# A change to a kernel

A Trainium2 kernel in raw Bass. Each change is traced through the code before it is run; then its result is given, and at the end why.

## The inputs

From the reference program:

~~~python
D_MODEL = 4096
BATCH = 1
SEQ = 256
DEPTH = 1
CHUNK = 64
WINDOW = 128
WIN_CHUNKS = WINDOW // CHUNK
ATTN_HEAD_DIM = 128
ATTN_Q_HEADS = D_MODEL // 256
ATTN_KV_HEADS = ATTN_Q_HEADS // 4
ATTN_WIDTH = ATTN_Q_HEADS * ATTN_HEAD_DIM
KV_WIDTH = ATTN_KV_HEADS * ATTN_HEAD_DIM
HGRN_HEADS = D_MODEL // 256
HGRN_EXPAND = 128
HGRN_HEAD_V = 128
HGRN_WIDTH = HGRN_HEADS * HGRN_EXPAND
HGRN_V_WIDTH = HGRN_HEADS * HGRN_HEAD_V
SPLITS = (ATTN_WIDTH, KV_WIDTH, KV_WIDTH, ATTN_WIDTH,
          HGRN_WIDTH, HGRN_WIDTH, HGRN_V_WIDTH, HGRN_V_WIDTH,
          D_MODEL, D_MODEL)
N_IN = int(sum(SPLITS))
SPLIT_POINTS = tuple(int(p) for p in np.cumsum(SPLITS)[:-1])
EPS = 1e-6
kernel_name = "hybrid_swa_sink_hgrn2_gated_merge"
_drawn_inputs = setup_inputs
def setup_inputs(seed: int = 0) -> dict:
    key = jax.random.key(seed)
    ks = jax.random.split(key, 10)
    f32 = jnp.float32
    x = jax.random.normal(ks[0], (BATCH, SEQ, D_MODEL), f32)
    norm_gain = 1.0 + 0.02 * jax.random.normal(ks[1], (DEPTH, D_MODEL), f32)
    w_in = jax.random.normal(ks[2], (DEPTH, D_MODEL, N_IN), f32) * D_MODEL ** -0.5
    attn_sinks = 0.5 * jax.random.normal(ks[3], (DEPTH, ATTN_Q_HEADS), f32)
    lb_logits = jax.random.normal(ks[4], (DEPTH + 1, HGRN_WIDTH), f32)
    hgrn_norm_gain = 1.0 + 0.02 * jax.random.normal(ks[5], (DEPTH, HGRN_V_WIDTH), f32)
    w_up_attn = jax.random.normal(ks[6], (DEPTH, ATTN_WIDTH, D_MODEL), f32) * ATTN_WIDTH ** -0.5
    w_up_hgrn = jax.random.normal(ks[7], (DEPTH, HGRN_V_WIDTH, D_MODEL), f32) * HGRN_V_WIDTH ** -0.5
    w_out = jax.random.normal(ks[8], (DEPTH, D_MODEL, D_MODEL), f32) * D_MODEL ** -0.5
    final_norm_gain = 1.0 + 0.02 * jax.random.normal(ks[9], (D_MODEL,), f32)
    return {"x": x, "norm_gain": norm_gain, "w_in": w_in, "attn_sinks": attn_sinks,
            "lb_logits": lb_logits, "hgrn_norm_gain": hgrn_norm_gain,
            "w_up_attn": w_up_attn, "w_up_hgrn": w_up_hgrn, "w_out": w_out,
            "final_norm_gain": final_norm_gain}
def setup_inputs(seed=0):
    import zlib
    import numpy as np
    out = dict(_drawn_inputs(seed))
    spreads = {}
    factors = {'norm_gain': 5.871, 'attn_sinks': 8.0, 'hgrn_norm_gain': 8.0, 'final_norm_gain': 2.81}
    for name, (base, spread) in spreads.items():
        noise = np.random.default_rng([zlib.crc32(name.encode()), seed]).standard_normal(out[name].shape)
        drawn = base * np.exp(spread * noise) if base else spread * noise
        out[name] = __import__('jax').numpy.asarray(drawn.astype(out[name].dtype))
    for name, factor in factors.items():
        out[name] = (out[name] * factor).astype(out[name].dtype)
    return out
~~~

## The kernel

This version passes the check below. Parts that the changes do not touch are left out, as marked.

~~~python
from contextlib import ExitStack
import concourse.bass as bass
from concourse import mybir
P = 128
F32 = mybir.dt.float32
F32R = mybir.dt.float32r
ALU = mybir.AluOpType
ACT = mybir.ActivationFunctionType
AX = mybir.AxisListType
AX_X = AX.X
SEQ = 256
TT = SEQ // P
D = 4096
KT = D // P
HD = 128
HEADS = 16
KVH = 4
GH = 4
GROUPS = HEADS // GH
CHUNK = 64
CHUNKS = SEQ // CHUNK
BLK = GH * HD
WID = HEADS * HD
UT = WID // P
NB = D // BLK
# ... lines 26 to 42 left out
T_AM = T_DIAG + P
T_SCAN = T_AM + P + SEEN
T_ID = T_SCAN + SEQ
# ... lines 46 to 53 left out
N_HG = GROUPS * 4 * KT
N_KV = N_HG + 2 * KT
N_AT = N_KV + GROUPS * 2 * KT
# ... lines 57 to 62 stand in the diff
        if isinstance(it, int):
            return (base + per * it + k) // unit
        assert per % unit == 0
        return it * (per // unit) + (base + k) // unit
    return c
def build(nc, x, norm_gain, w_in, attn_sinks, lb_logits, hgrn_norm_gain, w_up_attn, w_up_hgrn,
          w_out, final_norm_gain, tables, out):
    ctx = ExitStack()
    with ctx:
        def sb(name, shape, dt=F32):
            return ctx.enter_context(nc.sbuf_tensor(name, shape, dt))
        def sem(name):
            return ctx.enter_context(nc.semaphore(name))
# ... lines 76 to 84 left out
        k_att = sb("k_att", [P, GH, SEQ])
        v_att = sb("v_att", [P, TT, BLK])
# ... lines 87 to 95 left out
        def at(base, name, shape, dt=F32):
            n = 4
            for s in shape[1:]:
                n *= s
            return nc.alloc_sbuf_tensor_at(name, shape, dt, offset=base), base + n
        a_hi, b1 = at(region_base, "a_hi", [P, UT, SEQ], F32R)
        a_lo, b2 = at(b1, "a_lo", [P, UT, SEQ], F32R)
        b_hi, b3 = at(b2, "b_hi", [P, UT, SEQ], F32R)
        b_lo, _ = at(b3, "b_lo", [P, UT, SEQ], F32R)
        decay, q = at(region_base, "decay", [P, L_X + 1, SEQ])
        lev_m, q = at(q, "lev_m", [P, NL + 1, P])
        at_m, q = at(q, "at_m", [P, TT, P])
        fg, q = at(q, "fg", [P, SEQ])
        kf, q = at(q, "kf", [P, SEQ])
        gl, q = at(q, "gl", [P, SEQ])
        qn, q = at(q, "qn", [P, TT, NEAR])
        cross, q = at(q, "cross", [P, P])
        osq, q = at(q, "osq", [P, TT, HD])
        msq, q = at(q, "msq", [P, 8])
# ... lines 115 to 120 stand in the diff
        lbw, q = at(q, "lbw", [P, 80])
        xr, q = at(region_base, "xr", [P, TT, D])
        fgain, q = at(q, "fgain", [P, D])
        sq_o, q = at(q, "sq_o", [P, BLK])
        proj, _ = at(proj_base, "proj", [P, NB, GH * SEQ])
        sq_x, q = at(proj_base, "sq_x", [P, SQ])
        sq_v, q = at(q, "sq_v", [P, SQ])
        q = proj_base + 4 * 4 * GH * SEQ
        s_sb, q = at(q, "s_sb", [P, P + SEQ])
        p_t, q = at(q, "p_t", [P, 3, P])
        qw, q = at(q, "qw", [P, SEQ])
        aa, q = at(q, "aa", [P, TT, HD])
        mx, q = at(q, "mx", [P, 8])
        negm, q = at(q, "negm", [P, 8])
        rowsum, q = at(q, "rowsum", [P, 8])
        esink, q = at(q, "esink", [P, 8])
        den, q = at(q, "den", [P, 8])
        rden, q = at(q, "rden", [P, 8])
        turn_a, q = at(q, "turn_a", [P, TT, BLK])
        assert q <= proj_base + 4 * NB * GH * SEQ
        sig_b = k_att[:, :, :].rearrange("p h t -> p (h t)").rearrange("p (t n) -> p t n", t=TT)
        y_row = v_att
        acc = ctx.enter_context(nc.psum_tensor("acc", [P, 2, 2 * BLK], F32))
        lev = ctx.enter_context(nc.psum_tensor("lev", [P, 2 * 512], F32))
        mis = ctx.enter_context(nc.psum_tensor("mis", [P, 512], F32))
        outp = ctx.enter_context(nc.psum_tensor("outp", [P, 512], F32))
        w_landed = [sem(f"w_landed{i}") for i in range(RING)]
        hi_ready = sem("hi_ready")
        lo_ready = sem("lo_ready")
        pe_done = sem("pe_done")
        tile0_done = sem("tile0_done")
        ident_in, tab_in, vec_in, sink_in = sem("ident_in"), sem("tab_in"), sem("vec_in"), sem("sink_in")
        x_landed = [sem(f"x_landed{i}") for i in range(len(X_CUTS) - 1)]
        eps_set = sem("eps_set")
        xsq, xsq_v = sem("xsq"), sem("xsq_v")
        xs_sum, xs_root, xs_rs = sem("xs_sum"), sem("xs_root"), sem("xs_rs")
# ... lines 157 to 165 stand in the diff
        ends_used, masked, att_done = sem("ends_used"), sem("masked"), sem("att_done")
        ho_done, osq_done, root_done, rs_done = sem("ho_done"), sem("osq_done"), sem("root_done"), sem("rs_done")
        bb_done, bb_tr, b_hi_done, b_lo_done = sem("bb_done"), sem("bb_tr"), sem("b_hi_done"), sem("b_lo_done")
        qw_done, score_done, s_masked, mx_done, negm_done = sem("qw_done"), sem("score_done"), sem("s_masked"), sem("mx_done"), sem("negm_done")
        unseen_zero = sem("unseen_zero")
# ... lines 171 to 177 stand in the diff
        fs_sum, fs_root, fs_rs, stored = sem("fs_sum"), sem("fs_root"), sem("fs_rs"), sem("stored")
        fin_0, fin_1 = sem("fin_0"), sem("fin_1")
        ident = tab[:, T_ID:T_ID + P]
# ... lines 181 to 187 left out
        def level_scores(t, i):
# ... lines 189 to 191 left out
            elif i in INNER:
                o = lev[:, t * 512 + (i - 1) * half:t * 512 + i * half]
# ... lines 194 to 198 left out
        def near_scores(t):
            return lev[:, (t + 1) * 512 - NEAR:(t + 1) * 512]
        spots = [lev[:, 0:512], lev[:, 512:1024], mis[:, :], outp[:, :]]
        def heads(slot):
            return proj[:, bass.ds(slot, 1), :].rearrange("p one (h t) -> p (one h) t", h=GH)
        def flat(slot):
            return proj[:, bass.ds(slot, 1), :].rearrange("p one n -> p (one n)")
        def rows(slot):
# ... lines 207 to 212 stand in the diff
        @block.sync
        def _(sp):
# ... lines 215 to 219 left out
            def load_steps(n, w, col, steps, first=0):
                with sp.Fori(0, steps // (2 * RING)) as c:
                    for r in range(RING):
                        sp.wait_ge(lo_ready, c * (2 * RING) + n(2 * r - 2 * RING + 2))
                        sp.dma_start(raw[:, r, :, :], w[:, bass.ds(c * (2 * RING) + (first + 2 * r), 2), bass.ds(col, BLK)]
# ... lines 225 to 252 left out
            def load_tail(n, par):
                cols = bass.ds(n * BLK, BLK)
                sp.dma_start(xr[:, :, cols], x_rows[:, :, cols]).then_inc(xr_in[par], 16)
                sp.dma_start(fgain[:, cols], fgain_rows[:, cols]).then_inc(xr_in[par], 16)
# ... lines 257 to 273 left out
        def _(pe):
            def step_r(n, k, par, l_hi, l_lo, kt, last, free, rows_done=None):
# ... lines 276 to 278 left out
                outs = [(acc[:, par, t * BLK:(t + 1) * BLK], slice(t * P, (t + 1) * P)) for t in range(TT)]
# ... lines 280 to 284 left out
                for t, (o, tok) in enumerate(outs):
                    m = nc.tensor.matmul(o, l_hi[:, kt, tok], w_lo[:, s, :], start=False, stop=last)
# ... lines 287 to 299 stand in the diff
                    nc.tensor.matmul(level_scores(t, i), decay[:, i - 1, tok], late_half(decay[:, i - 1, tok], i),
                                     start=True, stop=True)
                nc.tensor.matmul(near_scores(t), kf[:, tok], qn[:, t, :], start=True, stop=True).then_inc(levels_done, 1)
            def hgrn_side(k, hd, slot, b, groups):
                if k == 8:
                    pe.wait_ge(dec_mul, hd(1))
                    nc.tensor.matmul(outp[:, SEQ:SEQ + P], decay[:, L_X, 0:P], decay[:, L_X, P:SEQ],
                                     start=True, stop=True).then_inc(cross_done, 1)
                    for t in range(TT):
                        nc.tensor.matmul(level_scores(t, 0), decay[:, L_END, t * P:(t + 1) * P],
                                         late_half(decay[:, L_G, t * P:(t + 1) * P], 0), start=True, stop=True)
                    levels(0)
                if k == 10:
                    levels(1)
                if k == 20:
                    pe.wait_ge(i_copied, groups)
                    pe.wait_ge(cross_copied, hd(1))
                    pe.wait_ge(att_done, hd(0) * 2 + 2)
                    iv = rows(slot + 2)[:, :, b * HD:(b + 1) * HD]
                    nc.tensor.matmul(outp[:, 0:P], at_m[:, 0, :], iv[:, 0, :], start=True, stop=True)
                    nc.tensor.matmul(outp[:, P:SEQ], at_m[:, 1, :], iv[:, 1, :], start=True, stop=False)
                    m = nc.tensor.matmul(outp[:, P:SEQ], cross[:, :], iv[:, 0, :], start=False, stop=True)
                    m.then_inc(ho_done, 1)
                if k == 28:
                    pe.wait_ge(bb_done, hd(1))
                    for t in range(TT):
                        m = nc.tensor.transpose(mis[:, t * P:(t + 1) * P], bb[:, t, :], ident)
                    m.then_inc(bb_tr, 1)
            def attn_scores(k, hd, g):
                if k == 13:
                    pe.wait_ge(qw_done, hd(1))
                    keys = k_att[:, bass.ds(g, 1), :].rearrange("p one t -> p (one t)")
                    nc.tensor.matmul(lev[:, 0:P], qw[:, 0:P], keys[:, 0:P], start=True, stop=True)
                    nc.tensor.matmul(lev[:, P:P + SEEN], qw[:, P:SEQ], keys[:, SEQ - SEEN:], start=True, stop=True).then_inc(score_done, 1)
            def attn_side(k, hd, g):
                if k == 5:
                    pe.wait_ge(unseen_zero, 1)
                    pe.wait_ge(p_exp, hd(1))
                    for i in range(3):
                        m = nc.tensor.transpose(mis[:, i * P:(i + 1) * P], s_sb[:, i * P:(i + 1) * P], ident)
# ... lines 340 to 346 stand in the diff
                    nc.tensor.matmul(outp[:, P:SEQ], p_t[:, 2, :], vh[:, 1, :], start=False, stop=True).then_inc(pv_done, 1)
                if k == 11:
                    pe.wait_ge(aa_done, hd(1))
                    for t in range(TT):
                        m = nc.tensor.transpose(lev[:, 512 + t * P:512 + (t + 1) * P], aa[:, t, :], ident)
                    m.then_inc(aa_tr, 1)
            pe.wait_ge(vec_in, 48)
            pe.wait_ge(ident_in, 16)
            nc.tensor.transpose(outp[:, 0:80], vrow[0:80, :], ident[0:80, 0:80]).then_inc(vec_tr, 1)
            def input_pair(p):
# ... lines 357 to 361 left out
                for i in range(2):
                    for t in range(TT):
                        kt = 2 * p + i
# ... lines 365 to 372 stand in the diff
                        kk = b * KT + k
# ... lines 374 to 428 stand in the diff
                            attn_scores(k % 16, lambda i, u=k // 16: (GROUPS - 1) * GH + u + 1 + i, GROUPS - 1)
                if side:
# ... lines 431 to 437 left out
            with hinted(pe, NB) as j:
                merge(count(N_AT, N_GATE, j), j, False)
            def project(n, before, first):
                for b in range(2):
                    for k in range(KT):
# ... lines 443 to 450 stand in the diff
        @block.scalar
        def _(act):
            def round_step(n, k, fresh=False):
# ... lines 454 to 457 left out
                nc.scalar.activation(w_hi[:, k % RING, :], raw[:, (k // 2) % RING, k % 2, :], ACT.Copy).then_inc(hi_ready, 1)
            def scaled(rows_sb, par, func):
                for t in range(TT):
                    m = nc.scalar.activation(rows_sb[:, t, :], acc[:, par, t * BLK:(t + 1) * BLK], func, scale=small[:, 8 + t:9 + t])
                return m
            def stage(rows_sb, par, n_end, func):
                act.wait_ge(pe_done, n_end)
                scaled(rows_sb, par, func).then_inc(staged, 1)
            def hgrn_epilogue(b, par, n_end, slot):
                if b == 2:
                    act.wait_ge(pe_done, n_end)
                    scaled(rows(slot + 2), par, ACT.Copy).then_inc(i_copied, 1)
                elif b == 3:
                    act.wait_ge(pe_done, n_end)
# ... lines 472 to 481 stand in the diff
                    nc.scalar.activation(gl[:, :], fg[:, :], ACT.Ln).then_inc(ln_done, 1)
                if k in (28, 30):
# ... lines 484 to 486 left out
            def hgrn_side(k, hd, groups, slot, b):
                if k == 13:
                    act.wait_ge(cross_done, hd(1))
                    nc.scalar.activation(cross[:, :], outp[:, SEQ:SEQ + P], ACT.Copy).then_inc(cross_copied, 1)
                if k == 24:
                    act.wait_ge(ho_done, hd(1))
                    for t in range(TT):
                        m = nc.scalar.activation(osq[:, t, :], outp[:, t * P:(t + 1) * P], ACT.Square, scale=SCALE,
                                                 accum_out=msq[:, t:t + 1])
                    m.then_inc(osq_done, 1)
                    act.wait_ge(osq_done, hd(1))
                    nc.scalar.activation(rs[:, 0:TT], msq[:, 0:TT], ACT.Sqrt, bias=eps_t[:, :]).then_inc(root_done, 1)
                if k == 31:
                    act.wait_ge(bb_tr, hd(1))
                    nc.scalar.activation(b_hi[:, bass.ds(hd(0), 1), :].rearrange("p one t -> p (one t)"), mis[:, 0:SEQ], ACT.Copy,
                                         scale=vec[:, bass.ds(hd(64), 1)]).then_inc(b_hi_done, 1)
            def attn_side(k, hd):
                if k == 5:
                    act.wait_ge(negm_done, hd(1))
                    cuts = (slice(0, P), slice(P + SEQ - SEEN, P + SEQ))
                    for t in range(TT):
                        nc.scalar.activation(s_sb[:, cuts[t]], s_sb[:, cuts[t]], ACT.Exp, bias=negm[:, t:t + 1],
                                             accum_out=rowsum[:, t:t + 1])
                    nc.scalar.activation(esink[:, 0:TT], negm[:, 0:TT], ACT.Exp, bias=sink[:, bass.ds(hd(0), 1)]).then_inc(p_exp, 1)
                if k == 9:
                    act.wait_ge(p_tr, hd(1))
                    nc.scalar.activation(p_t[:, :, :], mis[:, 0:3 * P].rearrange("p (i t) -> p i t", i=3), ACT.Copy).then_inc(pt_copied, 1)
                if k == 15:
                    act.wait_ge(aa_tr, hd(1))
                    nc.scalar.activation(a_hi[:, bass.ds(hd(0), 1), :].rearrange("p one t -> p (one t)"), lev[:, 512:512 + SEQ], ACT.Copy
                                         ).then_inc(a_hi_done, 1)
            def attn_load(k, g, qslot, b):
                if k == 12:
                    nc.scalar.activation(qw[:, :], heads(qslot)[:, b, :], ACT.Copy, scale=SCALE).then_inc(qw_done, 1)
# ... lines 521 to 532 left out
            def input_pair(p):
                act.wait_ge(x_tr, p + 1)
                for i in range(2):
                    kt = 2 * p + i
                    m = nc.scalar.activation(h_hi[:, kt, :], spots[p % 4][:, i * SEQ:(i + 1) * SEQ], ACT.Copy, scale=vec[:, kt:kt + 1])
                m.then_inc(h_hi_done, 1)
# ... lines 539 to 545 stand in the diff
                        if first and b == 0 and k % 2 == 0 and k // 2 + 1 < KT // 2:
                            input_pair(k // 2 + 1)
                        if first and b == 0:
                            if k + 2 < KT:
                                round_step(n, k + 2, fresh=True)
                            if k in SQ_AT:
                                x_squares(SQ_AT.index(k))
                            if k == KT - 2:
                                act.wait_ge(xs_sum, TT)
                                nc.scalar.activation(small[:, 6:8], small[:, 4:6], ACT.Sqrt, scale=1.0 / D, bias=eps_t[:, :]
                                                     ).then_inc(xs_root, 1)
                        else:
                            round_step(n, kk)
                        if first and b == 1 and k == 4:
                            act.wait_ge(sink_in, 16)
# ... lines 561 to 602 stand in the diff
                    elif k >= 16:
# ... lines 604 to 625 stand in the diff
                        else:
# ... lines 627 to 639 stand in the diff
                        if k < 48:
                            attn_load(k % 16, GROUPS - 1, ((GROUPS - 1) % 2) * 2, k // 16 + 1)
                        if k == 7:
                            act.wait_ge(pe_done, n(0))
                            scaled(rows(((GROUPS - 1) % 2) * 2 + 1), 1, ACT.Silu).then_inc(silu_done, 1)
                        attn_side(k % 16, lambda i: h0 + i)
                    if k == KT + 8:
                        act.wait_ge(pe_done, n(KT))
                        scaled(rows(j), 0, ACT.Sigmoid).then_inc(sig_a_done, 1)
                    if k == 2 * KT + 3:
                        act.wait_ge(pe_done, n(2 * KT))
                        scaled(sig_b, 1, ACT.Sigmoid).then_inc(sig_b_done, 1)
            merge(count(N_AT), 0, True)
            with hinted(act, NB) as j:
                merge(count(N_AT, N_GATE, j), j, False)
            def project(n, first, a):
                for b in range(2):
# ... lines 657 to 667 stand in the diff
                for t in range(TT):
                    act.wait_ge(res_done, i * 2 + (t + 1))
# ... lines 670 to 674 left out
            with hinted(act, NB // 2) as m:
                project(count(N_MERGE, 2 * KT, m), False, count(0, 2, m))
            nc.scalar.activation(small[:, 6:7], eps_t[:, :], ACT.Sqrt)
            squares(NB - 1)
# ... lines 679 to 681 left out
            act.wait_ge(gained, NB - 1)
            for i in range(len(FINAL) - 2):
                cols = slice(FINAL[i], FINAL[i + 1])
                nc.scalar.activation(xr[:, 1, cols], xr[:, 1, cols], ACT.Copy, scale=small[:, 5:6]).then_inc(fin_1, 1)
        @block.vector
        def _(dve):
            def rest_step(n, k):
# ... lines 689 to 697 stand in the diff
                    dve.wait_ge(fg_done, hd(1))
                    nc.vector.tensor_scalar(kf[:, :], fg[:, :], -1.0, 1.0, ALU.mult, ALU.add).then_inc(kf_done, 1)
# ... lines 700 to 719 left out
            def hgrn_side(k, hd, z_count, slot, b):
                if k in range(1, 8):
                    qh = heads(slot + 1)[:, b, :]
                    if k in (1, 5):
# ... lines 724 to 730 stand in the diff
                        kv = kf[:, :].rearrange("p (c two m) -> p c two m", two=2, m=m)
                        qv = qh.rearrange("p (c two m) -> p c two m", two=2, m=m)
# ... lines 733 to 766 left out
                if k == 27:
                    dve.wait_ge(rs_done, hd(1))
                    dve.wait_ge(silu_done, z_count)
# ... lines 770 to 778 left out
            def attn_side(k, hd, z_count, zslot, b):
# ... lines 780 to 797 left out
                if k == 12:
                    dve.wait_ge(rden_done, hd(1))
                    dve.wait_ge(pv_done, hd(1))
                    dve.wait_ge(silu_done, z_count)
# ... lines 802 to 848 left out
                    nc.vector.tensor_scalar(oml[:, :], lb[:, :], -1.0, 1.0, ALU.mult, ALU.add).then_inc(lb_ready, 1)
# ... lines 850 to 855 stand in the diff
                            if k + 2 < KT:
# ... lines 857 to 869 left out
                        if not side and b == 1:
                            lower_bound(k)
# ... lines 872 to 879 stand in the diff
                            hgrn_ahead(k, lambda i, b=b: hd(b + 1 + i), g, prev_slot, b + 1)
            hgrn_group(count(0), count(-GH, GH, 0), 0, 0, 4, False)
            with hinted(dve, GROUPS) as g:
                hgrn_group(count(0, 4 * KT, g), count(-GH, GH, g), g, (g % 2) * 4, ((g + 1) % 2) * 4, True)
            last_set = ((GROUPS - 1) % 2) * 4
# ... lines 885 to 892 stand in the diff
            with hinted(dve, GROUPS) as g:
                n = count(N_KV, 2 * KT, g)
                hd = count(-GH, GH, g)
# ... lines 896 to 911 stand in the diff
                        nc.vector.tensor_tensor(flat(j), flat(j), acc[:, 0, :], ALU.mult).then_inc(ya_done, 1)
            def add_b(j, n_end):
# ... lines 914 to 916 left out
                nc.vector.tensor_tensor(sb_flat, sb_flat, acc[:, 1, :], ALU.mult).then_inc(yb_part, 1)
# ... lines 918 to 923 stand in the diff
            def residual(i, par, n_end):
                cols = bass.ds(i * BLK, BLK)
                for t in range(TT):
# ... lines 927 to 930 left out
                    nc.vector.tensor_tensor(xr[:, t, cols], xr[:, t, cols], acc[:, par, t * BLK:(t + 1) * BLK], ALU.add
# ... lines 932 to 937 left out
            def project(n, first, a):
                for b in range(2):
                    for k in range(KT):
                        if first and b == 0 and k in Y_AT:
                            j = Y_AT.index(k)
# ... lines 943 to 951 stand in the diff
                                residual(a(b - 1), (b - 1) % 2, n(b * KT))
# ... lines 953 to 955 left out
            with hinted(dve, NB // 2) as m:
                project(count(N_MERGE, 2 * KT, m), False, count(0, 2, m))
            dve.wait_ge(xr_in[1], (NB // 2) * 32)
            residual(NB - 1, 1, N_MERGE + NB * KT)
            dve.wait_ge(rsq_done, 2 * NB)
# ... lines 961 to 963 left out
            dve.wait_ge(gained, NB - 1)
# ... lines 965 to 976 left out
def constant_tables(np):
# ... lines 978 to 984 left out
    for tile in range(TT):
        first = T_AM + tile * P
# ... lines 987 to 1011 left out
~~~

## The check

Each version is built for the chip and then run in the instruction-level simulator with its race detector on. The run must end, and the outputs must be finite and agree with the reference within bounds. A version can fail by a data race, a semaphore race, a deadlock, NaN or inf, wrong values, a read of memory that it has not written, or a refusal by the build. The simulator fills memory that was never written with NaN and refuses most reads of bytes that still belong to an earlier tile.

## Change 1, to the kernel above

~~~diff
--- before.py
+++ after.py
@@ -57,6 +57,15 @@
 N_GATE = 2 * KT + 2 * UT
 N_MERGE = N_AT + NB * N_GATE
 LEVEL_ARGS = [22, 23, 24, 25, 26]
+SUB = 32
+SUBS = P // SUB
+HG_TURN = {20: [0], 29: [1], 30: [2, 3], 0: [4], 8: [5, 6], 9: [7, 8], 10: [9, 10], 11: [11, 12], 12: [13, 14], 14: [15]}
+QA_FIRST = {14: [0], 16: [1], 18: [2, 3], 20: [4, 5], 21: [6, 7], 22: [8, 9], 23: [10, 11], 24: [12, 13], 25: [14, 15]}
+QA_FROM = 9
+Y_FROM = 4
+HG_STAGE = 16
+HG_FROM = 20
+HG_COPY = 17
 Y_AT = [0, 2] + [GH * (j - 1) for j in range(2, NB)]
 def count(base, per=0, it=0):
     def c(k=0, unit=1):
@@ -115,6 +124,7 @@
         rs, q = at(q, "rs", [P, 8])
         bb, q = at(q, "bb", [P, TT, HD])
         turn_h, q = at(q, "turn_h", [P, TT, BLK])
+        land_h, q = at(q, "land_h", [P, GH, SEQ])
         assert q <= b2
         x_in, q = at(region_base, "x_in", [P, TT, D])
         vrow, q = at(q, "vrow", [80, P])
@@ -157,9 +167,10 @@
         x_tr, h_hi_done, h_lo_done = sem("x_tr"), sem("h_hi_done"), sem("h_lo_done")
         vec_tr, vec_ready = sem("vec_tr"), sem("vec_ready")
         lb_chain, lb_exp, lb_ready = sem("lb_chain"), sem("lb_exp"), sem("lb_ready")
-        sig_f_done = sem("sig_f_done")
-        staged, turned = sem("staged"), sem("turned")
-        silu_done, i_copied, kv_copied, qa_copied = sem("silu_done"), sem("i_copied"), sem("kv_copied"), sem("qa_copied")
+        staged = sem("staged")
+        f_turned, q_turned, k_turned, qa_turned = sem("f_turned"), sem("q_turned"), sem("k_turned"), sem("qa_turned")
+        f_ready, q_ready, qa_ready = sem("f_ready"), sem("q_ready"), sem("qa_ready")
+        silu_done, i_copied, v_copied = sem("silu_done"), sem("i_copied"), sem("v_copied")
         fg_done, kf_done, ln_done, g_done = sem("fg_done"), sem("kf_done"), sem("ln_done"), sem("g_done")
         dec_args, dec_done, dec_mul = sem("dec_args"), sem("dec_done"), sem("dec_mul")
         levels_done, cross_done, cross_copied = sem("levels_done"), sem("cross_done"), sem("cross_copied")
@@ -171,7 +182,7 @@
         p_exp, den_done, rden_done = sem("p_exp"), sem("den_done"), sem("rden_done")
         p_tr, pt_copied, pv_done, aa_done, aa_tr, a_hi_done, a_lo_done = sem("p_tr"), sem("pt_copied"), sem("pv_done"), sem("aa_done"), sem("aa_tr"), sem("a_hi_done"), sem("a_lo_done")
         sig_a_done, sig_b_done, ya_done, yb_part, y_done = sem("sig_a_done"), sem("sig_b_done"), sem("ya_done"), sem("yb_part"), sem("y_done")
-        y_turned, y_back = sem("y_turned"), sem("y_back")
+        y_turned, y_ready = sem("y_turned"), sem("y_ready")
         y_hi_done, y_lo_done = sem("y_hi_done"), sem("y_lo_done")
         xr_in = [sem("xr_in0"), sem("xr_in1")]
         res_done, rsq_done, gained = sem("res_done"), sem("rsq_done"), sem("gained")
@@ -207,6 +218,7 @@
             return proj[:, bass.ds(slot, 1), :].rearrange("p one (t n) -> p (one t) n", t=TT)
         def hinted(engine, end):
             return nc.Fori(1, end, engines=(engine.engine,), hint_back_edge=True)
+        land = heads(NB - 1)
         def x_piece(col):
             return next(i for i in range(len(X_CUTS) - 1) if X_CUTS[i] <= col < X_CUTS[i + 1])
         block = ctx.enter_context(nc.Block())
@@ -287,13 +299,6 @@
                     if last and t == 0 and rows_done is not None:
                         m.then_inc(rows_done, 1)
                 m.then_inc(pe_done, 1)
-            def turn(par, rows_sb, n_staged):
-                pe.wait_ge(staged, n_staged)
-                for t in range(TT):
-                    for c in range(GH):
-                        m = nc.tensor.transpose(acc[:, par, c * SEQ + t * P:c * SEQ + (t + 1) * P],
-                                                rows_sb[:, t, c * P:(c + 1) * P], ident)
-                m.then_inc(turned, 1)
             def levels(t):
                 tok = slice(t * P, (t + 1) * P)
                 for i in INNER:
@@ -340,7 +345,7 @@
                     m.then_inc(p_tr, 1)
                 if k == 8:
                     pe.wait_ge(pt_copied, hd(1))
-                    pe.wait_ge(kv_copied, 2)
+                    pe.wait_ge(v_copied, 1)
                     vh = v_att[:, :, bass.ds(g * HD, HD)]
                     nc.tensor.matmul(outp[:, 0:P], p_t[:, 0, :], vh[:, 0, :], start=True, stop=True)
                     nc.tensor.matmul(outp[:, P:SEQ], p_t[:, 1, :], vh[:, 0, :], start=True, stop=False)
@@ -365,8 +370,8 @@
                         m = nc.tensor.transpose(spots[p % 4][:, (i * TT + t) * P:(i * TT + t + 1) * P],
                                                 x_in[:, t, kt * P:(kt + 1) * P], ident)
                 m.then_inc(x_tr, 1)
-            def hgrn_group(n, g, hd, nt, prev_slot, side):
-                before = [(i_copied, g), (silu_done, g * 2), (sig_f_done, g + 1), (silu_done, g * 2 + 1)]
+            def hgrn_group(n, g, hd, prev_slot, side):
+                before = [(i_copied, g), (silu_done, g), (staged, g * 2 + 1), (staged, g * 2 + 2)]
                 for b in range(4):
                     free = before[b] if side or b >= 2 else None
                     for k in range(KT):
@@ -374,55 +379,42 @@
                         if not side and b == 0 and k % 2 == 0:
                             pe.wait_ge(h_lo_done, k // 2 + 1)
                         step_r(n, kk, b % 2, h_hi, h_lo, k, k == KT - 1, free)
-                        if k == 16 and b in (1, 2):
-                            turn((b - 1) % 2, turn_h, nt(b))
                         if side:
                             hgrn_side(k, lambda i, b=b: hd(b + i), prev_slot, b, g)
                         elif b == 0 and k % 2 == 0 and k // 2 + 3 < KT // 2:
                             input_pair(k // 2 + 3)
             for p in range(3):
                 input_pair(p)
-            hgrn_group(count(0), 0, None, count(0), 4, False)
+            hgrn_group(count(0), 0, None, 4, False)
             with hinted(pe, GROUPS) as g:
-                hgrn_group(count(0, 4 * KT, g), g, count(-GH, GH, g), count(0, 2, g), ((g + 1) % 2) * 4, True)
+                hgrn_group(count(0, 4 * KT, g), g, count(-GH, GH, g), ((g + 1) % 2) * 4, True)
             last_set = ((GROUPS - 1) % 2) * 4
             n = count(N_HG)
-            before = [(i_copied, GROUPS), (silu_done, 2 * GROUPS), (kv_copied, 1), (kv_copied, 2)]
+            before = [(i_copied, GROUPS), (silu_done, GROUPS), (staged, 2 * GROUPS + 1), (v_copied, 1)]
             for b in range(4):
                 for k in range(KT):
                     kk = b * KT + k
                     free = before[b]
                     step_r(n, kk, b % 2, h_hi, h_lo, k, k == KT - 1, free)
-                    if k == 16 and b in (1, 3):
-                        turn((b - 1) % 2, turn_h, 2 * GROUPS + {1: 1, 3: 2}[b])
                     hgrn_side(k, lambda i, b=b: (GROUPS - 1) * GH + b + i, last_set, b, GROUPS)
                     if b == 3 and k >= 16:
+                        if k == 28:
+                            pe.wait_ge(k_turned, 1)
                         attn_scores(k % 16, lambda i: i, 0)
-            def attn_blocks(n, hd, g, nt):
-                before = [(qa_copied, g + 1), (silu_done, g + (2 * GROUPS + 1))]
+            def attn_blocks(n, hd, g):
+                before = [(staged, g + (2 * GROUPS + 2)), (silu_done, g + (GROUPS + 1))]
                 for b in range(2):
                     for k in range(KT):
                         kk = b * KT + k
                         step_r(n, kk, b % 2, h_hi, h_lo, k, k == KT - 1, before[b])
-                        if k == 7 and b == 1:
-                            turn(0, turn_a, nt(1))
                         attn_side(k % 16, lambda i, u=kk // 16: hd(u + i), g)
                         attn_scores(k % 16, lambda i, u=kk // 16: hd(u + 1 + i), g if kk < 48 else g + 1)
             with hinted(pe, GROUPS) as g:
-                attn_blocks(count(N_KV, 2 * KT, g), count(-GH, GH, g), g - 1, count(2 * GROUPS + 1, 1, g))
-            def y_turn(j):
-                pe.wait_ge(y_done, j + 1)
-                for t in range(TT):
-                    for c in range(GH):
-                        m = nc.tensor.transpose(lev[:, c * SEQ + t * P:c * SEQ + (t + 1) * P],
-                                                y_row[:, t, c * P:(c + 1) * P], ident)
-                m.then_inc(y_turned, 1)
+                attn_blocks(count(N_KV, 2 * KT, g), count(-GH, GH, g), g - 1)
             def merge(n, j, side):
-                before = [(qa_copied, GROUPS), (silu_done, 3 * GROUPS)] if side else [(ya_done, j), (yb_part, j)]
+                before = [(staged, 3 * GROUPS + 1), (silu_done, 2 * GROUPS)] if side else [(ya_done, j), (yb_part, j)]
                 for k in range(2 * KT):
                     step_r(n, k, k // KT, h_hi, h_lo, k % KT, k % KT == KT - 1, before[k // KT])
-                    if not side and k == 8:
-                        y_turn(j - 1)
                     if side:
                         attn_side(k % 16, lambda i, u=k // 16: (GROUPS - 1) * GH + u + i, GROUPS - 1)
                         if k < 48:
@@ -443,8 +435,6 @@
                         if first and b == 0 and k % GH == 0:
                             pe.wait_ge(y_lo_done, k // GH + 1)
                         step_r(n, b * KT + k, b, h_hi, h_lo, k, k == KT - 1, before[b], tile0_done)
-                        if first and b == 0 and k == 8:
-                            y_turn(NB - 1)
             project(count(N_MERGE), [(ya_done, NB), (yb_part, NB)], True)
             with hinted(pe, NB // 2) as m:
                 project(count(N_MERGE, 2 * KT, m), [(res_done, m * 4 - 2), (res_done, m * 4)], False)
@@ -472,10 +462,10 @@
                     scaled(rows(slot + 3), par, ACT.Silu).then_inc(silu_done, 1)
                 else:
                     stage(turn_h, par, n_end, ACT.Sigmoid if b == 0 else ACT.Silu)
-            def hgrn_turned(b, par, n_turned, slot):
-                if b < 2:
-                    act.wait_ge(turned, n_turned)
-                    nc.scalar.activation(flat(slot + b), acc[:, par, :], ACT.Copy).then_inc(sig_f_done if b == 0 else silu_done, 1)
+            def hgrn_copy(b, g, slot):
+                act.wait_ge(f_turned if b == 0 else q_turned, g + 1)
+                nc.scalar.activation(flat(slot + b), land_h[:, :, :].rearrange("p h t -> p (h t)"), ACT.Copy
+                                     ).then_inc(f_ready if b == 0 else q_ready, 1)
             def hgrn_ahead(k, hd):
                 if k == 20:
                     act.wait_ge(fg_done, hd(1))
@@ -539,7 +529,7 @@
             input_pair(0)
             round_step(count(0), 0, fresh=True)
             round_step(count(0), 1, fresh=True)
-            def hgrn_group(n, hd, g, nt, slot, prev_slot, side, first=False):
+            def hgrn_group(n, hd, g, slot, prev_slot, side, first=False):
                 for b in range(4):
                     for k in range(KT):
                         kk = b * KT + k
@@ -561,42 +551,36 @@
                             act.wait_ge(xs_rs, 1)
                             act.wait_ge(lb_chain, 2)
                             nc.scalar.activation(lbw[:, 0:32], lbw[:, 0:32], ACT.Exp).then_inc(lb_exp, 1)
-                        if k == 12 and not (first and b == 0):
+                        if k == (HG_STAGE if b in (1, 2) else 12) and not (first and b == 0):
                             pb = (b - 1) % 4
                             hgrn_epilogue(pb, pb % 2, n(b * KT), slot if b else prev_slot)
-                        if k == 21 and not (first and b == 0):
-                            hgrn_turned((b - 1) % 4, (b - 1) % 2, nt(b), slot if b else prev_slot)
+                        if k == HG_COPY and b >= 2:
+                            hgrn_copy(b - 2, g, slot)
                         if side:
                             hgrn_side(k, lambda i, b=b: hd(b + i), g, prev_slot, b)
                         if side or b == 3:
                             hgrn_ahead(k, lambda i, b=b: hd(b + 1 + i))
-            hgrn_group(count(0), count(-GH, GH, 0), 0, count(0), 0, 4, False, first=True)
+            hgrn_group(count(0), count(-GH, GH, 0), 0, 0, 4, False, first=True)
             with hinted(act, GROUPS) as g:
-                hgrn_group(count(0, 4 * KT, g), count(-GH, GH, g), g, count(0, 2, g), (g % 2) * 4, ((g + 1) % 2) * 4, True)
+                hgrn_group(count(0, 4 * KT, g), count(-GH, GH, g), g, (g % 2) * 4, ((g + 1) % 2) * 4, True)
             last_set = ((GROUPS - 1) % 2) * 4
             n = count(N_HG)
             for b in range(4):
                 for k in range(KT):
                     if b == 3 and k == 28:
-                        act.wait_ge(qa_copied, 1)
+                        act.wait_ge(qa_ready, 1)
                     round_step(n, b * KT + k)
+                    if b == 1 and k == HG_STAGE:
+                        stage(turn_h, 0, n(KT), ACT.Copy)
                     if k == 12:
                         if b == 0:
                             hgrn_epilogue(3, 1, n(0), last_set)
-                        elif b == 1:
-                            stage(turn_h, 0, n(KT), ACT.Copy)
                         elif b == 2:
                             act.wait_ge(pe_done, n(2 * KT))
-                            scaled(v_att, 1, ACT.Copy).then_inc(kv_copied, 1)
-                        else:
+                            scaled(v_att, 1, ACT.Copy).then_inc(v_copied, 1)
+                        elif b == 3:
+                            act.wait_ge(k_turned, 1)
                             stage(turn_h, 0, n(3 * KT), ACT.Copy)
-                    if k == 21:
-                        if b == 1:
-                            act.wait_ge(turned, 2 * GROUPS + 1)
-                            nc.scalar.activation(k_att[:, :, :], acc[:, 0, :].rearrange("p (h t) -> p h t", h=GH), ACT.Copy).then_inc(kv_copied, 1)
-                        elif b == 3:
-                            act.wait_ge(turned, 2 * GROUPS + 2)
-                            nc.scalar.activation(flat(0), acc[:, 0, :], ACT.Copy).then_inc(qa_copied, 1)
                     hgrn_side(k, lambda i, b=b: (GROUPS - 1) * GH + b + i, GROUPS, last_set, b)
                     if b < 3:
                         hgrn_ahead(k, lambda i, b=b: (GROUPS - 1) * GH + b + 1 + i)
@@ -604,22 +588,21 @@
                         attn_load(k % 16, 0, 0, 0)
             with hinted(act, GROUPS) as g:
                 n = count(N_KV, 2 * KT, g)
-                nt = count(2 * GROUPS + 1, 1, g)
                 hd = count(-GH, GH, g)
                 for b in range(2):
                     for k in range(KT):
                         kk = b * KT + k
                         if k % 16 == 12:
-                            act.wait_ge(qa_copied, g if kk < 48 else g + 1)
+                            act.wait_ge(qa_ready, g if kk < 48 else g + 1)
                         round_step(n, kk)
                         if k == 7 and b == 0:
                             act.wait_ge(pe_done, n(0))
                             scaled(rows(((g + 1) % 2) * 2 + 1), 1, ACT.Silu).then_inc(silu_done, 1)
                         if k == 7 and b == 1:
                             stage(turn_a, 0, n(KT), ACT.Copy)
-                        if k == 12 and b == 1:
-                            act.wait_ge(turned, nt(1))
-                            nc.scalar.activation(flat((g % 2) * 2), acc[:, 0, :], ACT.Copy).then_inc(qa_copied, 1)
+                        if k == QA_FROM + SUBS * SUBS and b == 1:
+                            act.wait_ge(qa_turned, g)
+                            nc.scalar.activation(flat((g % 2) * 2), flat(NB - 1), ACT.Copy).then_inc(qa_ready, 1)
                         attn_side(k % 16, lambda i, u=kk // 16: hd(u + i))
                         if kk < 48:
                             attn_load(k % 16, g - 1, ((g + 1) % 2) * 2, kk // 16 + 1)
@@ -627,13 +610,13 @@
                             attn_load(k % 16, g, (g % 2) * 2, 0)
             def y_copy(j):
                 act.wait_ge(y_turned, j + 1)
-                nc.scalar.activation(flat(j), lev[:, :], ACT.Copy).then_inc(y_back, 1)
+                nc.scalar.activation(flat(j), flat(NB - 1), ACT.Copy).then_inc(y_ready, 1)
             def merge(n, j, side):
                 for k in range(N_GATE):
                     if side and k == 12:
-                        act.wait_ge(qa_copied, GROUPS)
+                        act.wait_ge(qa_ready, GROUPS)
                     round_step(n, k)
-                    if not side and k == 12:
+                    if not side and k == Y_FROM + SUBS * SUBS + 1:
                         y_copy(j - 1)
                     if side and k < 2 * KT:
                         h0 = (GROUPS - 1) * GH + k // 16
@@ -657,11 +640,9 @@
                     for k in range(KT):
                         if first and b == 0 and k in Y_AT:
                             j = Y_AT.index(k)
-                            act.wait_ge(y_back, j + 1)
+                            act.wait_ge(y_ready, j + 1)
                             nc.scalar.activation(h_hi[:, j * GH:(j + 1) * GH, :], heads(j), ACT.Copy).then_inc(y_hi_done, 1)
                         round_step(n, b * KT + k)
-                        if first and b == 0 and k == 12:
-                            y_copy(NB - 1)
                         if k == 6 and not (first and b == 0):
                             squares(a(b - 1))
             def squares(i):
@@ -689,9 +670,19 @@
                 dve.wait_ge(hi_ready, n(k + 1))
                 nc.vector.tensor_tensor(w_lo[:, k % RING, :], raw[:, (k // 2) % RING, k % 2, :],
                                         w_hi[:, k % RING, :].bitcast(F32), ALU.subtract).then_inc(lo_ready, 1)
+            def turn_part(dst, rows_sb, i):
+                a, q = i // SUBS, i % SUBS
+                src = rows_sb[a * SUB:(a + 1) * SUB].rearrange("p t (h q r) -> p q t h r", h=GH, q=SUBS)[:, q]
+                to = dst[q * SUB:(q + 1) * SUB].rearrange("p h (t a j) -> p a t h j", t=TT, a=SUBS)[:, a]
+                return nc.vector.transpose(to, src)
+            def hgrn_turn(k, dst, done):
+                for i in HG_TURN.get(k, []):
+                    m = turn_part(dst, turn_h, i)
+                    if i == SUBS * SUBS - 1:
+                        m.then_inc(done, 1)
             def hgrn_ahead(k, hd, f_count, slot, b):
                 if k == 18:
-                    dve.wait_ge(sig_f_done, f_count)
+                    dve.wait_ge(f_ready, f_count)
                     dve.wait_ge(lb_ready, 2)
                     f = heads(slot)[:, b, :]
                     nc.vector.tensor_scalar(fg[:, :], f, oml[:, bass.ds(hd(0), 1)], lb[:, bass.ds(hd(0), 1)], ALU.mult, ALU.add).then_inc(fg_done, 1)
@@ -724,7 +715,7 @@
                         dve.wait_ge(dec_done, hd(0) * 2 + (k + 3) // 4)
                     if k == 1:
                         dve.wait_ge(kf_done, hd(1))
-                        dve.wait_ge(silu_done, z_count - 1)
+                        dve.wait_ge(q_ready, z_count)
                     if k in INNER:
                         m = HALVES[k]
                         dv = decay[:, k - 1, :].rearrange("p (c two m) -> p c two m", two=2, m=m)
@@ -850,6 +841,13 @@
             def hgrn_group(n, hd, g, slot, prev_slot, side):
                 for b in range(4):
                     for k in range(KT):
+                        if k == HG_FROM and b == 1:
+                            dve.wait_ge(staged, g * 2 + 1)
+                            if side:
+                                dve.wait_ge(q_ready, g)
+                        if k == HG_FROM and b == 2:
+                            dve.wait_ge(staged, g * 2 + 2)
+                            dve.wait_ge(f_ready, g + 1)
                         if not side and b == 0 and k % 2 == 0 and k // 2 + 1 < KT // 2:
                             input_pair(k // 2 + 1)
                         if not side and b == 0:
@@ -872,8 +870,12 @@
                         if not side and b == 1 and k == 0:
                             dve.wait_ge(h_lo_done, KT // 2)
                             nc.vector.memset(lev_m[:, :, :], 0.0)
+                        if b == 1 and k > HG_STAGE or b == 2 and k < HG_STAGE:
+                            hgrn_turn(k, land_h, f_turned)
+                        if b == 2 and k > HG_STAGE or b == 3 and k < HG_STAGE:
+                            hgrn_turn(k, land_h, q_turned)
                         if side:
-                            hgrn_side(k, lambda i, b=b: hd(b + i), g * 2, prev_slot, b)
+                            hgrn_side(k, lambda i, b=b: hd(b + i), g, prev_slot, b)
                         if b == 3:
                             hgrn_ahead(k, lambda i: hd(GH + i), g + 1, slot, 0)
                         elif side:
@@ -885,8 +887,19 @@
             n = count(N_HG)
             for b in range(4):
                 for k in range(KT):
+                    if k == HG_FROM and b == 1:
+                        dve.wait_ge(staged, 2 * GROUPS + 1)
+                    if k == min(QA_FIRST) and b == 3:
+                        dve.wait_ge(staged, 2 * GROUPS + 2)
                     rest_step(n, b * KT + k)
-                    hgrn_side(k, lambda i, b=b: (GROUPS - 1) * GH + b + i, 2 * GROUPS, last_set, b)
+                    if b == 1 and k > HG_STAGE or b == 2 and k < HG_STAGE:
+                        hgrn_turn(k, k_att, k_turned)
+                    if b == 3:
+                        for i in QA_FIRST.get(k, []):
+                            m = turn_part(heads(0), turn_h, i)
+                            if i == SUBS * SUBS - 1:
+                                m.then_inc(qa_ready, 1)
+                    hgrn_side(k, lambda i, b=b: (GROUPS - 1) * GH + b + i, GROUPS, last_set, b)
                     if b < 3:
                         hgrn_ahead(k, lambda i, b=b: (GROUPS - 1) * GH + b + 1 + i, GROUPS, last_set, b + 1)
             nc.vector.memset(s_sb[:, P:P + SEQ - SEEN], 0.0).then_inc(unseen_zero, 1)
@@ -896,16 +909,27 @@
                 for b in range(2):
                     for k in range(KT):
                         kk = b * KT + k
+                        if b == 1 and k == QA_FROM:
+                            dve.wait_ge(staged, g + (2 * GROUPS + 2))
+                            dve.wait_ge(qa_ready, g)
                         rest_step(n, kk)
-                        attn_side(k % 16, lambda i, u=kk // 16: hd(u + i), g + 2 * GROUPS, ((g + 1) % 2) * 2 + 1, kk // 16)
+                        attn_side(k % 16, lambda i, u=kk // 16: hd(u + i), g + GROUPS, ((g + 1) % 2) * 2 + 1, kk // 16)
+                        if b == 1 and QA_FROM <= k < QA_FROM + SUBS * SUBS:
+                            m = turn_part(land, turn_a, k - QA_FROM)
+                            if k == QA_FROM + SUBS * SUBS - 1:
+                                m.then_inc(qa_turned, 1)
             def merge(n, j, side):
                 for k in range(N_GATE):
+                    if not side and k == Y_FROM:
+                        dve.wait_ge(y_done, j)
                     rest_step(n, k)
                     if side and k < 2 * KT:
                         zs = ((GROUPS - 1) % 2) * 2 + 1
-                        attn_side(k % 16, lambda i: (GROUPS - 1) * GH + k // 16 + i, 3 * GROUPS, zs, k // 16)
+                        attn_side(k % 16, lambda i: (GROUPS - 1) * GH + k // 16 + i, 2 * GROUPS, zs, k // 16)
                     if k == 3 and not side:
                         add_b(j - 1, n(0))
+                    if not side:
+                        y_turn(k, y_turned)
                     if k == 2 * KT + UT + 3:
                         dve.wait_ge(pe_done, n(2 * KT + UT))
                         dve.wait_ge(sig_a_done, j + 1)
@@ -918,6 +942,11 @@
                 dve.wait_ge(yb_part, j + 1)
                 dve.wait_ge(ya_done, j + 1)
                 nc.vector.tensor_tensor(y_row[:, :, :].rearrange("p t n -> p (t n)"), flat(j), sb_flat, ALU.add).then_inc(y_done, 1)
+            def y_turn(k, done):
+                if Y_FROM <= k < Y_FROM + SUBS * SUBS:
+                    m = turn_part(land, y_row, k - Y_FROM)
+                    if k == Y_FROM + SUBS * SUBS - 1:
+                        m.then_inc(done, 1)
             merge(count(N_AT), 0, True)
             with hinted(dve, NB) as j:
                 merge(count(N_AT, N_GATE, j), j, False)
@@ -943,9 +972,13 @@
                             dve.wait_ge(y_hi_done, j + 1)
                             nc.vector.tensor_tensor(h_lo[:, j * GH:(j + 1) * GH, :], heads(j),
                                                     h_hi[:, j * GH:(j + 1) * GH, :].bitcast(F32), ALU.subtract).then_inc(y_lo_done, 1)
+                        if first and b == 0 and k == Y_FROM:
+                            dve.wait_ge(y_done, NB)
                         rest_step(n, b * KT + k)
                         if first and b == 0 and k == 3:
                             add_b(NB - 1, N_MERGE)
+                        if first and b == 0:
+                            y_turn(k, y_ready)
                         if not (first and b == 0):
                             if k == 3:
                                 dve.wait_ge(xr_in[(b - 1) % 2], (a(b - 1, 2) + 1) * 32)
~~~

### Trace

1. Hunks in order.
 - Constants: `SUB`, `SUBS`, `HG_TURN`, `QA_FIRST`, `QA_FROM=9`, `Y_FROM=4`, `HG_STAGE=16`, `HG_FROM=20`, `HG_COPY=17`.
 - SBUF: new `land_h` [P, 4, 256], 4096 bytes, after `turn_h`, under `assert q <= b2`.
 - Semaphores: `sig_f_done`, `turned`, `kv_copied`, `qa_copied`, `y_back` go. `f_turned`, `q_turned`, `k_turned`, `qa_turned`, `f_ready`, `q_ready`, `qa_ready`, `v_copied`, `y_ready` arrive.
 - `land = heads(NB - 1)`: slot 7 of `proj` becomes a landing buffer.
 - PE: `turn` and `y_turn` removed; the `before` lists now use `staged`.
 - ACT: stage of `turn_h` moves to k=16 for b=1 and b=2; `hgrn_copy` at k=17; copies from `land_h` and slot 7 replace copies from PSUM.
 - DVE: `turn_part` does 32x32 transposes; waits added; `y_turn` in merge and project.

2. `turn_part` geometry. For i=6, a=1 and q=2. The source is partitions 32..63, shape [32, 2, 4, 32], features h*128+64+r. The destination is partitions 64..95, tokens t*128+32+j. A blockwise transpose puts in[p,t,h,r] at out[r,t,h,p], that is feature 64+r, token 32+p. This is the right transpose. The Trainium skill gives VectorE 32x32 block transposes SBUF to SBUF. There is one SBUF input, so the two-input quadrant hazard does not arise. The index values closed this.

3. Schedule coverage. `HG_TURN` in issue order is 20:[0], 29:[1], 30:[2,3], then the next b: 0:[4], 8:[5,6], 9:[7,8], 10:[9,10], 11:[11,12], 12:[13,14], 14:[15]. That is all 16, with the increment on 15. `QA_FIRST` also covers 0..15, ending at k=25. The attention turn runs k=9..24 and the merge turn k=4..19. All complete.

4. Space. `turn_a` ends at slot 4 plus 1536+1536+1024+1024+192+4096 = 9408 bytes, so proj offset 25792. Slot 7 starts at 28672, so `land` is clear of it. The `land_h` total depends on left-out sizes (`L_X`, `NL`, `NEAR`); the limit `b2` is 32768 bytes. With around eight decay levels the sum is near 27 KB, so there is no sign of overflow.

5. PE acc reuse. `before[2]=(staged, g*2+1)` and `before[3]=(staged, g*2+2)`. For g=0, f is staged at b=1 (staged=1) and q at b=2 (staged=2). Each is the read of the acc half that the next block reuses. `silu_done` now counts one per group, and the lists `(silu_done, g)`, `(silu_done, GROUPS)`, `(silu_done, g + (GROUPS + 1))` match. Closed.

6. `land_h`: write f, copy f, write q, copy q. f turns end at DVE b=2 k=14 (`f_turned`). ACT copies at b=2 k=17 after `act.wait_ge(f_turned ..., g + 1)`. DVE starts q at b=2 k=20 after `dve.wait_ge(f_ready, g + 1)`. q ends at b=3 k=14, and ACT copies at b=3 k=17. The next f turn waits `q_ready, g`. Nothing waits in a circle. Both directions are guarded.

7. `turn_h`: can ACT overwrite f while DVE still transposes it? Trip g=0, `side` false.
 - ACT b=1 k=16: `hgrn_epilogue(0, ...)` stages f into `turn_h`; staged=1.
 - DVE b=1 k=20 waits staged 1, and reads `turn_h` for i=0..3 in b=1, then i=4..14 in b=2 up to k=12, and i=15 at b=2 k=14.
 - ACT b=2 k=16: `hgrn_epilogue(1, ...)` calls `stage(turn_h, par, n_end, Silu)`. Its only wait is `act.wait_ge(pe_done, n_end)` with n_end = n(64).
 - pe_done at n(64) means weight steps 0..63 are finished. Their low parts come from DVE rest steps up to b=1 k=31. Turns i=4..15 are issued after those.
 - The wait on `f_turned` comes only at ACT k=17, after the overwrite has been issued.

8. Does the weight ring supply the missing order? ACT `round_step` for k=16 precedes the stage. Its wait lines are left out, but reusing slot `k % RING` needs at most that step 16-RING has been consumed. `RING` is at least 2, since ACT rounds steps 0 and 1 before any step is consumed. So the latest DVE step it can imply is rest step 14. In the DVE loop `rest_step` comes before `hgrn_turn` in the same trip, so i=15 at k=14 comes after that `lo_ready` increment. A larger ring leaves more turns uncovered: with `RING` 4 the implied step is 12, and i=13, 14 and 15 are all loose. The raw loads wait on still older `lo_ready` counts.

9. Could another ACT wait in that stretch help? For g=0, b=2, `hgrn_side` and `hgrn_ahead` are skipped (`if side`, `if side or b == 3`). In later groups `hgrn_side` at k=13 waits `cross_done`, which rests on `dec_mul` from the DVE work at k up to about 8, before turns at 9..14. No printed wait covers i=15. The Trainium skill states that the engines run unsynchronised unless a semaphore stands between them, so this is a write-after-read that nothing orders. The old code had PE's `turned` awaited by ACT at k=21, well before the next stage; that wait went with the block.

10. The sister cases. f of group g+1 overwrites q of group g after ACT waited `q_turned` at b=3 k=17. In the K section, `act.wait_ge(k_turned, 1)` stands before the Q stage. `turn_a` is restaged only after ACT's `qa_turned` wait. These are guarded; only f to q is bare.

11. `y_ready` has seven increments by ACT and the eighth by DVE in project at k=19. The eighth follows `add_b(7)`, which depends on `sig_a_done` 8, issued by ACT at k=40 of merge 7, after `y_copy(6)` at k=21. So the increments are ordered. ACT needs y_ready 8 at k=24, after k=19, so there is no cycle. Slot 7 as `land`: sigmoid for j=7 is written at k=40 after the last copy at k=21, and the last turn into it waits `y_done, NB`. Closed.

12. `qa_ready`: the first increment is by DVE at b=3 k=25, and later ones are by ACT after `qa_turned`, which DVE raises after `dve.wait_ge(qa_ready, g)`. Ordered.

13. Weighing. The one fault is the unguarded overwrite of `turn_h` at ACT b=2 k=16 against DVE turn 15 (and likely earlier ones), present from the first group. Values could come out right under favourable timing, but the race detector should find the pair unordered. The forecast is a data race on `turn_h`. The remaining doubt is the left-out body of `round_step`.

Verdict before the run: it fails with a data race (chance of passing: 15 in 100).

### Result

The version failed with a data race.

~~~text
RaceCondition: Single-core race (core 0)
WRITE(turn_h_65) without proper synchronization with prior op READ(turn_h_65) which is DVE instruction #144, but this WRITE is only synchronized with DVE instructions through #143.
Prior Instruction I-12811 : DVE StreamTranspose out=[dt.float32@land_h_66_set+32864:[[1024, 32], [128, 2], [256, 4], [1, 32]]] in=[dt.float32@turn_h_65_set+98336:[[1024, 32], [128, 8], [1, 32]]] 
Current Instruction I-9275 : ACT Activation wait:S[pe_done]>=64 out=[dt.float32@turn_h_65_set:[[1024, 128], [1, 512]]] in=[dt.float32@acc_set+1024:[[2048, 128], [1, 512]], 0, dt.float32@small_set+8:[[16, 128], [1, 1]], 0] func=ActivationFunctionType.Silu 
~~~

## Trying a fix

Step 7 found it: the Silu write waiting on `S[pe_done]>=64` is the q stage at `HG_STAGE`. Offset 98336 is 96*1024+32, so `turn_part` i=13, DVE #144, still reads `turn_h`; the ACT write is ordered only through #143. `f_turned` must be awaited before that stage.

~~~diff
--- before.py
+++ after.py
@@ -554,4 +554,6 @@
                         if k == (HG_STAGE if b in (1, 2) else 12) and not (first and b == 0):
                             pb = (b - 1) % 4
+                            if b == 2:
+                                act.wait_ge(f_turned, g + 1)
                             hgrn_epilogue(pb, pb % 2, n(b * KT), slot if b else prev_slot)
                         if k == HG_COPY and b >= 2:
~~~

`f_turned` rises on turn 15, after every read of f, so ACT's q stage follows them all. DVE reaches it at b=2 k=14, needing rounded steps only through 14, while ACT waits after rounding step 16; no cycle shows. The count `g + 1` is the one `hgrn_copy` already awaits. The q-to-f, K-to-Q and `turn_a` reuses have waits. The remaining risk is a later fault, hidden by the first, in left-out lines. Chance of passing: 83 in 100.

The patched version passed the check.

The pass confirms that the `f_turned` wait ahead of the q stage removes the reported race and that the check finds no second failure; the patched version was not run on a chip. It cures the fault. ACT's q stage now comes after DVE's last turn of f, and the same wait inside `hgrn_copy`, when its argument `b` is 0, is now redundant. No other place to mend shows in the printed lines.

## Why change 1 failed

The deciding rule, from the Trainium skill's architecture page, is that the engines run in parallel and only semaphores order them, so a staging buffer that one engine reads and another writes may be refilled only after a wait that covers its last read. Before the change ACT's wait for PE's `turned` at k=21 stood between one stage and the next. A chip would be exposed to the same overwrite; whether its timing would bring it about was not tried.

The trace in hindsight. Step 7 decided it: the write waits for `pe_done` alone and `f_turned` is awaited one trip late. Step 8 inferred that the ring order cannot cover piece 15 for any `RING` of at least 2. Its case of `RING` 4, leaving 13, 14 and 15 loose, fits the piece named in the message. `RING` and the waits of `round_step` are left out, so that value stays likely. Step 9 rests partly on left-out DVE lines, and step 4 guessed the decay sizes; the build's acceptance settles the space. The patched version's pass supports the guards that steps 6, 10, 11 and 12 found; the trace named no second fault.

To carry over. When the reader of a buffer moves to another engine, or the wait that covered its reads is removed or moved, check that the write that refills the buffer is ordered after the last read, by a direct wait or through a chain of semaphores. Weight-ring order covers only the work issued up to the step that it implies, which lags by the ring's depth; count on it only where the last read lies within that work.
